# A change to a kernel

A Trainium2 kernel in raw Bass. Each change is traced through the code before it is run; then its result is given, and at the end why.

## The inputs

From the reference program:

~~~python
D_MODEL = 1024
BATCH = 1
SEQ = 1024
DEPTH = 1
PLE_DIM = 256
D_MIX = D_MODEL
GLA_WIDTH = D_MIX // 2
GDN_WIDTH = D_MIX - GLA_WIDTH
GLA_HEADS = 4
GLA_DV = GLA_WIDTH // GLA_HEADS
GLA_DK = GLA_DV // 2
GLA_GATE_RANK = 16
GLA_GATE_NORM = 16.0
GDN_HEADS = 4
GDN_DK = GDN_WIDTH // GDN_HEADS
GDN_DV = GDN_WIDTH // GDN_HEADS
GDN_QKV = 2 * GDN_HEADS * GDN_DK + GDN_HEADS * GDN_DV
CONV_WIDTH = 4
CHUNK = 64
N_EXPERTS = 32
TOP_K = 4
D_FF = D_MODEL
SWIGLU_LIMIT = 7.0
SWIGLU_ALPHA = 1.702
MOE_BLOCK = 128
EPS = 1e-6
IN_SPLITS = (GLA_HEADS * GLA_DK, GLA_HEADS * GLA_DK, GLA_WIDTH, GLA_WIDTH, GLA_GATE_RANK,
             GDN_QKV, GDN_WIDTH, GDN_HEADS, GDN_HEADS)
D_IN = 2 * GLA_HEADS * GLA_DK + 2 * GLA_WIDTH + GLA_GATE_RANK + GDN_QKV + GDN_WIDTH + 2 * GDN_HEADS
kernel_name = 'hybrid_gla_gdn_moe_ple_block'
_drawn_inputs = setup_inputs
def setup_inputs(seed: int = 0) -> dict:
    key = jax.random.key(seed)
    ks = jax.random.split(key, 24)
    f32 = jnp.float32
    def nrm(k, shape, scale):
        return jax.random.normal(k, shape, f32) * scale
    def gain(k, shape):
        return 1.0 + 0.02 * jax.random.normal(k, shape, f32)
    dt = jnp.exp(jax.random.uniform(ks[9], (DEPTH, GDN_HEADS), f32, math.log(1e-3), math.log(1e-1)))
    return {
        'x': nrm(ks[0], (BATCH, SEQ, D_MODEL), 1.0),
        'p': nrm(ks[1], (DEPTH, BATCH, SEQ, PLE_DIM), 1.0),
        'g_mix': gain(ks[2], (DEPTH, D_MODEL)),
        'w_in': nrm(ks[3], (DEPTH, D_MODEL, D_IN), D_MODEL ** -0.5),
        'w_gla_gate': nrm(ks[4], (DEPTH, GLA_GATE_RANK, GLA_HEADS * GLA_DK), GLA_GATE_RANK ** -0.5),
        'b_gla_gate': nrm(ks[5], (DEPTH, GLA_HEADS * GLA_DK), 0.1),
        'g_gla_out': gain(ks[6], (DEPTH, GLA_DV)),
        'w_conv': nrm(ks[7], (DEPTH, CONV_WIDTH, GDN_QKV), CONV_WIDTH ** -0.5),
        'gdn_a_log': jnp.log(jax.random.uniform(ks[8], (DEPTH, GDN_HEADS), f32, 1.0, 16.0)),
        'gdn_dt_bias': dt + jnp.log(-jnp.expm1(-dt)),
        'g_gdn_out': gain(ks[10], (DEPTH, GDN_DV)),
        'w_out': nrm(ks[11], (DEPTH, D_MIX, D_MODEL), D_MIX ** -0.5),
        'g_moe': gain(ks[12], (DEPTH, D_MODEL)),
        'w_router': nrm(ks[13], (DEPTH, D_MODEL, N_EXPERTS), D_MODEL ** -0.5),
        'b_router': nrm(ks[14], (DEPTH, N_EXPERTS), 0.01),
        'w_gate_up': nrm(ks[15], (DEPTH, N_EXPERTS, D_MODEL, 2 * D_FF), D_MODEL ** -0.5),
        'b_gate_up': nrm(ks[16], (DEPTH, N_EXPERTS, 2 * D_FF), 0.01),
        'w_down': nrm(ks[17], (DEPTH, N_EXPERTS, D_FF, D_MODEL), D_FF ** -0.5),
        'b_down': nrm(ks[18], (DEPTH, N_EXPERTS, D_MODEL), 0.01),
        'g_ple_in': gain(ks[19], (DEPTH, D_MODEL)),
        'w_ple_gate': nrm(ks[20], (DEPTH, D_MODEL, D_MODEL), D_MODEL ** -0.5),
        'w_ple_proj': nrm(ks[21], (DEPTH, PLE_DIM, D_MODEL), PLE_DIM ** -0.5),
        'g_ple_post': gain(ks[22], (DEPTH, D_MODEL)),
        'g_final': gain(ks[23], (D_MODEL,)),
    }
def setup_inputs(seed=0):
    import zlib
    import numpy as np
    out = dict(_drawn_inputs(seed))
    spreads = {}
    factors = {'b_gate_up': 8.0,
     'b_down': 8.0,
     'g_ple_in': 21.683,
     'g_ple_post': 21.101,
     'g_final': 8.476}
    for name, (base, spread) in spreads.items():
        noise = np.random.default_rng([zlib.crc32(name.encode()), seed]).standard_normal(out[name].shape)
        drawn = base * np.exp(spread * noise) if base else spread * noise
        out[name] = jnp.asarray(drawn.astype(out[name].dtype))
    for name, factor in factors.items():
        out[name] = (out[name] * factor).astype(out[name].dtype)
    return out
~~~

## The kernel

This version passes the check below. Parts that the changes do not touch are left out, as marked.

~~~python
from contextlib import ExitStack, contextmanager
import numpy as np
import concourse.bass as bass
from concourse import mybir
F32 = mybir.dt.float32
F32R = mybir.dt.float32r
BF16 = mybir.dt.bfloat16
I32 = mybir.dt.int32
U32 = mybir.dt.uint32
ALU = mybir.AluOpType
ACT = mybir.ActivationFunctionType
AX = mybir.AxisListType
P = 128
T, D = 1024, 1024
NT, KT = T // P, D // P
C = 64
NC = T // C
NH = 4
GK = 64
# ... lines 20 to 22 left out
HALF = 512
# ... lines 24 to 27 left out
ROUNDS = -(-T // CAP)
# ... lines 29 to 33 left out
K_ID, K_TRI, K_CHUNK, K_HALF, K_STRICT, K_ONES, K_LEVEL = 0, 128, 256, 384, 640, 768, 896
# ... lines 35 to 41 left out
def constants():
    i = np.arange(P)
    same = (i[:, None] // C) == (i[None, :] // C)
# ... lines 45 to 48 left out
    for r in range(2):
        k[:, K_HALF + r * P:K_HALF + (r + 1) * P] = (i[:, None] // C) == r
# ... lines 51 to 73 left out
IN_PIECES += [(kind, j) for kind in ("gv", "gr", "dz") for j in range(NH)] + [("gqk", 2), ("gqk", 3)]
Y, GN, BETA, BN, EBN, KDS, BKE, SP, AB = range(9)
def project(nc, g, sem):
# ... lines 77 to 79 left out
    BANKS, RING_W = 4, 3
    SMALL, FIRST_QKV, FIRST_BACK = KINDS.index(("small", 0)), KINDS.index(("qkv", 0)), KINDS.index(("gv", 0))
    last_unit = {i: UNITS.index((i, 1)) for i in range(len(KINDS))}
    BACK = [u for u, (i, _) in enumerate(UNITS) if KINDS[i][0] in ("gv", "gr", "dz")]
    with ExitStack() as ph:
        def sb(name, shape, dt=F32):
            return ph.enter_context(nc.sbuf_tensor(name, shape, dt))
        n_hi, n_lo = sb("n_hi", [P, KT, T], F32R), sb("n_lo", [P, KT, T], F32R)
        w = sb("w_in_pieces", [P, 2, D])
        w_hi, w_lo = sb("w_in_hi", [P, RING_W, D], F32R), sb("w_in_lo", [P, RING_W, D], F32R)
        work = sb("project_work", [P, 6, T + 4])
# ... lines 91 to 94 left out
        ps = ph.enter_context(nc.psum_tensor("project_psum", [P, 8, HALF], F32))
# ... lines 96 to 110 left out
        ident = g.k[:, K_ID:K_ID + P]
# ... lines 112 to 115 left out
        acc = [work[:, 2 + i, 0:T] for i in range(2)]
        sg = work[:, 4, 0:T]
        sq = [work[:, 5, 0:T], work[:, 4, 0:T]]
        rt = [work[:, 2, 0:T], work[:, 3, 0:T]]
        glrT = across[0:40].rearrange("p a c -> p (a c)")
        soft = [work[:, 4 + i, 0:T] for i in range(2)]
        starts = work[:, 5, 0:T]
        rows = [work[:, i, 0:HALF] for i in range(2)]
# ... lines 124 to 156 left out
        def _(pool):
            for n, u in enumerate(BACK):
                i, h = UNITS[u]
                kind, j = KINDS[i]
                if kind == "gv":
# ... lines 162 to 166 left out
                with nc.allow_non_contiguous_dma(reason="the 128 columns of one head"):
                    pool.dma_start(dst.rearrange("(t p) d -> p t d", p=P)[:, 4 * h:4 * h + 4, j * P:(j + 1) * P],
                                   rows[n % 2].rearrange("p (t c) -> p t c", t=4)).then_inc(rows_out[n % 2], 16)
# ... lines 170 to 172 left out
        def _(pe):
            def turn_tile(t):
                pe.wait_ge(scaled, t + 1)
                for q in range(2):
# ... lines 177 to 179 left out
                    for i in range(4):
                        k = 4 * q + i
                        mm = pe.transpose(ps[:, q, i * P:(i + 1) * P], xs[t % 2][:, k * P:(k + 1) * P], ident)
                    mm.then_inc(turned, 1)
            def unit(u):
                i, h = UNITS[u]
                bank, cols = 2 + u % BANKS, slice(h * HALF, (h + 1) * HALF)
# ... lines 187 to 190 left out
                mm = split_product(pe, ps[:, bank, :], lambda k: w_hi[:, i % RING_W, k * P:(k + 1) * P], lambda k: w_lo[:, i % RING_W, k * P:(k + 1) * P],
# ... lines 192 to 212 left out
            def turn_back(n):
# ... lines 214 to 221 left out
                for t in range(4):
                    mm = pe.transpose(ps[:, 6 + n % 2, t * P:(t + 1) * P], across[:, n % 2, t * P:(t + 1) * P], ident)
# ... lines 224 to 254 left out
        def _(act):
# ... lines 256 to 298 left out
            def keep_back(n):
# ... lines 300 to 302 left out
                if n < 2 * NH:
                    if n >= 2:
                        act.wait_ge(rows_out[n % 2], 16 * (n // 2))
                    act.copy(rows[n % 2], ps[:, 6 + n % 2, :]).then_inc(gv_kept, 1)
# ... lines 307 to 334 left out
            for u, (i, h) in enumerate(UNITS):
# ... lines 336 to 338 left out
                cols = slice(h * HALF, (h + 1) * HALF)
                if kind == "gqk":
                    act.activation(g.gqkT[:, j, cols], src, ACT.Copy,
                                   scale=GK ** -0.5 if j < 2 else 1.0).then_inc(emptied, 1)
# ... lines 343 to 385 left out
        def _(dve):
            dve.memset(g.eps[:], EPS).then_inc(g.setup_done, 1)
            def keep_lo(t):
                for q in range(2):
                    ks, cols = slice(4 * q, 4 * q + 4), slice(t * P, (t + 1) * P)
# ... lines 391 to 415 left out
            def gate_running_sums():
# ... lines 417 to 425 left out
                dve.memset(starts.rearrange("p (c i) -> p c i", i=C)[:, :, 0:1], 0.0).then_inc(reset_done, 1)
# ... lines 427 to 453 left out
            for j in range(NQKV):
                for tap in range(TAPS):
                    col = g.par[:, R_CONV + tap * NQKV + j:R_CONV + tap * NQKV + j + 1]
                    seen = raw[j % 2][:, tap:tap + T]
# ... lines 458 to 473 left out
                dve.reciprocal(rt[j % 2], rt[j % 2]).then_inc(l2_inv, 1)
                dve.wait_ge(l2_inv, j + 1)
                dve.scalar_tensor_tensor(out=g.qkvT[:, j, :], in0=g.qkvT[:, j, :], scalar=P ** -0.5 if j < NH else 1.0,
                                         in1=rt[j % 2], op0=ALU.mult, op1=ALU.mult).then_inc(l2_done, 1)
            def gate_product(m):
                n = 2 * NH + m
                dve.wait_ge(gate_sig, m + 1)
                dve.wait_ge(rows_out[n % 2], 16 * (n // 2))
                dve.tensor_tensor(rows[n % 2], ps[:, 6 + n % 2, :], gsig[n % 2], ALU.mult).then_inc(gate_kept, 1)
            ahead = FIRST_BACK + 3
            for j in range(6):
                l2_scale(j)
                if j % 2 == 1:
                    split(ahead + j // 2)
            for m in range(4 * NH):
                if m % 2 == 0 and ahead + 3 + m // 2 < len(KINDS):
                    split(ahead + 3 + m // 2)
                if m < 2:
                    l2_scale(6 + m)
                gate_product(m)
def w_in_pieces(w_in):
    first = {"gqk": C_GQK, "qkv": C_QKV, "gv": C_GV, "gr": C_GR, "dz": C_DZ}
    small = np.zeros((D, P), np.float32)
    small[:, 0:16], small[:, 32:40] = w_in[0, :, C_GLR:C_GLR + 16], w_in[0, :, C_DAB:C_DAB + 8]
    cols = [small if kind == "small" else w_in[0, :, first[kind] + j * P:first[kind] + (j + 1) * P] for kind, j in IN_PIECES]
    return np.ascontiguousarray(np.concatenate(cols, axis=1).reshape(KT, P, -1, P).transpose(2, 1, 0, 3).reshape(-1, P, D))
def gla(nc, g, sem):
    STEPS = [("diag", p) for p in range(2)] + [(l, p) for l in range(LEVELS) for p in range(2)]
    with ExitStack() as ph:
        def sb(name, shape, dt=F32):
            return ph.enter_context(nc.sbuf_tensor(name, shape, dt))
        b = g.b
        A = sb("gla_scores", [P, NH, NT, C])
        cut = sb("gla_level_masks", [P, 1 + LEVELS, C])
# ... lines 508 to 514 stand in the diff
        stat = sb("gla_stat", [P, 2, NT, NH])
        gate = sb("gla_gate_in", [P, 2, HALF])
        on = sb("gla_out_normed", [P, 2, HALF])
        ps = ph.enter_context(nc.psum_tensor("gla_psum", [P, 8, HALF], F32))
        gv_in, gate_in = sem("gv_in"), [sem(f"gate_in{i}") for i in range(2)]
        zeroed, decay_done, q_done, k_done = sem("zeroed"), sem("level_decay"), sem("q_level"), sem("k_level")
        masks_done, q_dist, k_dist = sem("level_masks"), sem("q_distance"), sem("k_distance")
        score_done, kept = sem("scores"), sem("scores_kept")
        edge_exp, chunk_exp, qe_done, last_dist, kd_done = sem("edge_exp"), sem("chunk_exp"), sem("q_decayed"), sem("last_dist"), sem("k_decayed")
        k_turned, k_natural, added, state_done = sem("k_turned"), sem("k_natural"), sem("state_added"), sem("state_done")
        out_done, squares, roots, inverses, normed, o_turned, o_kept = (sem(n) for n in ("out", "out_squares", "out_roots", "out_inverse", "out_normed", "out_turned", "out_kept"))
        ident = g.k[:, K_ID:K_ID + P]
        block = ph.enter_context(nc.Block())
        def bank_of(step, parity):
            return 2 * (step % 4) + parity
        def halves(ap, level):
            m = 1 << level
            v = ap.rearrange("p (a i) -> p a i", i=2 * m)
            return v[:, :, 0:m], v[:, :, m:2 * m]
        def middle(level, p):
            m = 1 << level
            return b[:, p, :].rearrange("p (a i) -> p a i", i=2 * m)[:, :, m - 1:m].to_broadcast([P, T // (2 * m), m])
        @block.sync
        def _(sp):
            sp.dma_start(g.gv[:], g.gv_dram.rearrange("(t p) d -> p t d", p=P)).then_inc(gv_in, 16)
            for t in range(NT):
                if t >= 2:
                    sp.wait_ge(normed, NH * (t - 1))
                sp.dma_start(gate[:, t % 2, :], g.gates_dram[0].rearrange("(t p) d -> t p d", p=P)[t]).then_inc(gate_in[t % 2], 16)
# ... lines 544 to 550 stand in the diff
                level, p = STEPS[n]
                if n >= 4:
                    pool.wait_ge(q_done, n - 3)
                    pool.wait_ge(k_done, n - 3)
                pool.tensor_tensor(halves(dist[:, n % 2, :], level)[0], middle(level, p), halves(b[:, p, :], level)[0], ALU.subtract).then_inc(k_dist, 1)
            k_distance(2)
            k_distance(3)
            for n in range(2, len(STEPS)):
                level, p = STEPS[n]
                pool.wait_ge(decay_done, n - 1)
# ... lines 561 to 567 stand in the diff
                    k_distance(n + 2)
        @block.tensor
        def _(pe):
            for n, (level, p) in enumerate(STEPS):
                if n >= 2:
                    pe.wait_ge(q_done, n - 1)
                    pe.wait_ge(k_done, n - 1)
                if n >= 4:
                    pe.wait_ge(kept, 2 * (n - 3))
                for parity in range(2):
                    rows = slice(GK * parity, GK * (parity + 1))
                    for c in range(NC):
                        t, r = c // 2, c % 2
                        cols = slice(c * C, (c + 1) * C)
                        kk, qq = (g.gqkT[rows, 2 + p, cols], g.gqkT[rows, p, cols]) if level == "diag" else (K[rows, n % 2, cols], Q[rows, n % 2, cols])
                        mm = pe.matmul(ps[C * r:C * (r + 1), bank_of(n, parity), t * C:(t + 1) * C], kk, qq, start=True, stop=True)
                    mm.then_inc(score_done, 1)
            for q in range(4):
                p, half = q // 2, q % 2
                pe.wait_ge(kd_done, p + 1)
                pe.wait_ge(kept, 2 * len(STEPS))
                for i in range(4):
# ... lines 590 to 596 stand in the diff
                    pe.wait_ge(k_natural, 4)
                    pe.wait_ge(gv_in, 16)
                if c >= 4:
                    pe.wait_ge(state_done, 2 * (c - 3))
                for h in range(NH):
                    p, e = h // 2, h % 2
# ... lines 603 to 608 stand in the diff
                    pe.wait_ge(o_kept, t - 1)
# ... lines 610 to 635 stand in the diff
                act.wait_ge(q_dist, n - 1)
                act.wait_ge(k_dist, n - 1)
                act.activation(dist[:, n % 2, :], dist[:, n % 2, :], ACT.Exp, scale=1.0 / 16).then_inc(decay_done, 1)
            act.wait_ge(q_done, len(STEPS) - 2)
            act.wait_ge(k_done, len(STEPS) - 2)
            for p in range(2):
                act.activation(dist[:, p, :], b[:, p, :], ACT.Exp, scale=1.0 / 16).then_inc(chunk_exp, 1)
            act.activation(dec[:], b[:].rearrange("p a (c i) -> p a c i", i=C)[:, :, :, C - 1], ACT.Exp, scale=1.0 / 16).then_inc(chunk_exp, 1)
            for p in range(2):
                act.wait_ge(last_dist, p + 1)
                act.activation(Q[:, p, :], Q[:, p, :], ACT.Exp, scale=1.0 / 16).then_inc(chunk_exp, 1)
            for t in range(NT):
                act.wait_ge(out_done, t + 1)
                for h in range(NH):
                    act.activation(dist[:, 0, h * P:(h + 1) * P], ps[:, 4 + t % 2, h * P:(h + 1) * P], ACT.Square,
                                   accum_out=stat[:, 0, t, h:h + 1]).then_inc(squares, 1)
                act.wait_ge(squares, NH * (t + 1))
                act.activation(stat[:, 1, t, :], stat[:, 0, t, :], ACT.Sqrt, scale=1.0 / P, bias=g.eps[:, 0:1]).then_inc(roots, 1)
                if t >= 1:
                    act.wait_ge(o_turned, t)
                    act.activation(g.mixA[:, :, (t - 1) * P:t * P], ps[:, 6 + (t - 1) % 2, :].rearrange("p (h c) -> p h c", h=NH),
                                   ACT.Copy, scale=g.par[:, R_GLA:R_GLA + 1]).then_inc(o_kept, 1)
            act.wait_ge(o_turned, NT)
            act.activation(g.mixA[:, :, (NT - 1) * P:T], ps[:, 6 + (NT - 1) % 2, :].rearrange("p (h c) -> p h c", h=NH),
                           ACT.Copy, scale=g.par[:, R_GLA:R_GLA + 1]).then_inc(o_kept, 1)
        @block.vector
        def _(dve):
            def q_distance(n):
                level, p = STEPS[n]
                if n >= 4:
                    dve.wait_ge(q_done, n - 3)
                    dve.wait_ge(k_done, n - 3)
                dve.tensor_tensor(halves(dist[:, n % 2, :], level)[1], halves(b[:, p, :], level)[1], middle(level, p), ALU.subtract).then_inc(q_dist, 1)
            def q_level(n):
                level, p = STEPS[n]
                dve.wait_ge(decay_done, n - 1)
                if n >= 4:
                    dve.wait_ge(score_done, 2 * (n - 1))
                dve.tensor_tensor(halves(Q[:, n % 2, :], level)[1], halves(g.gqkT[:, p, :], level)[1], halves(dist[:, n % 2, :], level)[1],
                                  ALU.mult).then_inc(q_done, 1)
            def keep(n):
                level, p = STEPS[n]
                mask = cut[:, 0 if level == "diag" else 1 + level, :]
                for parity in range(2):
                    dve.wait_ge(score_done, 2 * n + parity + 1)
                    dve.copy_predicated(A[:, 2 * p + parity], mask.bitcast(I32).unsqueeze(1).to_broadcast([P, NT, C]),
                                        ps[:, bank_of(n, parity), :].rearrange("p (t c) -> p t c", t=NT)).then_inc(kept, 1)
            q_distance(2)
            q_distance(3)
            for r in range(2):
                rows, cols = slice(C * r, C * (r + 1)), slice(C * r, C * (r + 1))
                dve.tensor_copy(cut[rows, 0, :], g.k[rows, K_ID:K_ID + P][:, cols]).then_inc(masks_done, 1)
# ... lines 688 to 694 stand in the diff
                    q_level(n + 2)
                if n + 4 < len(STEPS):
                    q_distance(n + 4)
            for p in range(2):
                v = b[:, p, :].rearrange("p (a i) -> p a i", i=C)
                dve.wait_ge(score_done, 2 * len(STEPS))
                dve.tensor_tensor(Q[:, p, :].rearrange("p (a i) -> p a i", i=C), v[:, :, C - 1:C].to_broadcast([P, NC, C]), v,
# ... lines 702 to 724 stand in the diff
                dve.wait_ge(gate_in[t % 2], 16 * (t // 2 + 1))
                if t >= 2:
                    dve.wait_ge(o_turned, t - 1)
                for h in range(NH):
# ... lines 729 to 734 stand in the diff
            return ph.enter_context(nc.sbuf_tensor("dn_" + name, shape, dt))
        G = NH * P
        E_ = sb("pair_decay", [P, NT, G])
        LT = sb("lower_T", [P, NT, G])
        inv_T = sb("inv_T", [P, NT, G])
        inv = sb("inv", [P, NT, G])
        aqk = sb("scores_T", [P, NT, G])
        bk = sb("beta_k", [P, NT, G])
        tmp = sb("tmp", [P, 6, G])
        small, decS = g.small, g.decS
        S = sb("state", [P, 2, G])
        stat = sb("stat", [P, 2, NT, NH])
        ps = ph.enter_context(nc.psum_tensor("dn_psum", [P, 8, HALF], F32))
        wT, u = E_, LT
        ident, tri = g.k[:, K_ID:K_ID + P], g.k[:, K_TRI:K_TRI + P]
        def heads(ap):
            return ap.rearrange("p (h c) -> p h c", h=NH)
        def over(ap):
            return ap.unsqueeze(2).to_broadcast([P, NH, P])
        gate_in = [sem(f"gate_in{i}") for i in range(2)]
        scaled, rows_done, kq_done, kv_turned = sem("scaled_triangles"), sem("rows"), sem("kk_qk"), sem("kv_turned")
        row_exp, apart, pair_exp, prod, masked, qd_done, nat_done, v_done = (sem(n) for n in (
            "row_exp", "apart", "pair_exp", "products", "scores_masked", "q_decayed", "k_natural", "v_natural"))
        cut0, inv0, first_turned, first_kept = sem("first_cut"), sem("inv_T_first"), sem("first_turned"), sem("first_kept")
        cut, x_done, x_kept, z_done, z_used, t_done, t_kept = (sem(n) for n in (
            "cut", "x_done", "x_kept", "z_done", "z_used", "inv_turned", "inv_kept"))
        sol_done, w_kept, u_kept = sem("sol_done"), sem("w_kept"), sem("u_kept")
        s_zero, ws_done, delta_done, upd_done, s_decayed, s_done = (sem(n) for n in (
            "state_zero", "ws_done", "delta", "update", "state_decayed", "state"))
        out_done, squares, roots, inverses, normed, o_turned, o_kept = (sem(n) for n in (
            "out", "out_squares", "out_roots", "out_inverse", "out_normed", "out_turned", "out_kept"))
        ROWS, BROW, KK, QK, KN, VN, TURN = 0, 1, 2, 3, 4, 5, 6
        STEPS = [(l, t) for l in range(1, LEVELS) for t in range(NT)]
        NORM_GATE, NORM_ON = [4, 5], [2, 3]
        block = ph.enter_context(nc.Block())
        @block.sync
        def _(sp):
            sp.wait_ge(w_kept, NT)
            for t in range(NT):
                if t >= 2:
                    sp.wait_ge(normed, NH * (t - 1))
                sp.dma_start(tmp[:, NORM_GATE[t % 2], :], g.gates_dram[1].rearrange("(t p) d -> t p d", p=P)[t]).then_inc(gate_in[t % 2], 16)
        @block.gpsimd
        def _(pool):
            pool.memset(S[:, 0, :], 0.0).then_inc(s_zero, 1)
            for t in range(NT):
# ... lines 781 to 788 left out
                pool.tensor_tensor(heads(inv_T[:, t, :]), ident.unsqueeze(1).to_broadcast([P, NH, P]), heads(tmp[:, 5, :]),
# ... lines 790 to 798 left out
            for c in range(NC - 1):
# ... lines 800 to 804 left out
                pool.tensor_tensor(heads(S[:, (c + 1) % 2, :]), heads(S[:, c % 2, :]), over(decS[:, r, t, :]), ALU.mult).then_inc(s_decayed, 1)
        @block.tensor
        def _(pe):
            def mm4(bank, lhs, rhs, **kw):
                for h in range(NH):
                    mm = pe.matmul(ps[:, bank, h * P:(h + 1) * P], lhs(h), rhs(h), start=True, stop=True)
                return mm
            ones = g.k[:, K_ONES:K_ONES + P]
            for t in range(NT):
                cols = slice(t * P, (t + 1) * P)
# ... lines 815 to 828 left out
                for bank, at in ((KN, NH), (VN, 2 * NH)):
                    for h in range(NH):
                        mm = pe.transpose(ps[:, bank, h * P:(h + 1) * P], g.qkvT[:, at + h, cols], ident)
                    mm.then_inc(kv_turned, 1)
            for t in range(NT):
# ... lines 834 to 836 left out
                for h in range(NH):
                    mm = pe.transpose(ps[:, TURN + t % 2, h * P:(h + 1) * P], inv_T[:, t, h * P:(h + 1) * P], ident)
# ... lines 839 to 842 left out
            for s in range(N + 2):
# ... lines 844 to 860 left out
                if s >= 2 and STEPS[s - 2][0] < LEVELS - 1:
# ... lines 862 to 866 left out
                    for h in range(NH):
                        mm = pe.transpose(ps[:, 4 + q % 2, h * P:(h + 1) * P], part(inv_T[:, t, :], h), ident)
                    mm.then_inc(t_done, 1)
            for t in range(NT):
                cols = slice(t * P, (t + 1) * P)
# ... lines 872 to 880 left out
            def turn_out(t):
                pe.wait_ge(normed, NH * (t + 1))
                if t >= 1:
                    pe.wait_ge(o_kept, t)
                for h in range(NH):
                    mm = pe.transpose(ps[:, 6, h * P:(h + 1) * P], part(tmp[:, NORM_ON[t % 2], :], h), ident)
                mm.then_inc(o_turned, 1)
            for c in range(NC):
                t, r = c // 2, c % 2
                rows = slice(C * r, C * (r + 1))
                cols = slice(t * P + C * r, t * P + C * (r + 1))
# ... lines 892 to 900 left out
                state = S[:, c % 2, :]
                for h in range(NH):
                    mm = pe.matmul(ps[rows, c % 2, h * P:(h + 1) * P], wT[:, t, h * P + C * r:h * P + C * (r + 1)], part(state, h),
                                   start=True, stop=True)
                mm.then_inc(ws_done, 1)
                if r == 0 and t >= 2:
                    pe.wait_ge(normed, NH * (t - 1))
                for h in range(NH):
                    mm = pe.matmul(ps[rows, 4 + t % 2, h * P:(h + 1) * P], g.qkvT[:, h, cols], part(state, h),
                                   start=(h == 0), stop=False, skip_group_check=True)
                pe.wait_ge(delta_done, c + 1)
                if c < NC - 1:
                    if c >= 2:
                        pe.wait_ge(s_done, c - 1)
                    for h in range(NH):
                        mm = pe.matmul(ps[:, 2 + c % 2, h * P:(h + 1) * P], g.qkvT[rows, NH + h, t * P:(t + 1) * P],
                                       tmp[rows, t % 2, h * P:(h + 1) * P], start=True, stop=True)
                    mm.then_inc(upd_done, 1)
                if r == 0 and t >= 2:
                    turn_out(t - 2)
                if r == 1:
                    pe.wait_ge(masked, NT)
                    for h in range(NH):
                        mm = pe.matmul(ps[:, 4 + t % 2, h * P:(h + 1) * P], part(aqk[:, t, :], h), part(tmp[:, t % 2, :], h),
                                       start=False, stop=(h == NH - 1), skip_group_check=True)
                    mm.then_inc(out_done, 1)
            turn_out(NT - 2)
            turn_out(NT - 1)
        @block.scalar
        def _(act):
# ... lines 931 to 964 left out
            def keep_out(t):
                act.wait_ge(o_turned, t + 1)
                act.activation(g.mixB[:, :, t * P:(t + 1) * P], heads(ps[:, 6, :]), ACT.Copy, scale=g.par[:, R_GDN:R_GDN + 1]).then_inc(o_kept, 1)
            for t in range(NT):
                act.wait_ge(out_done, t + 1)
# ... lines 970 to 978 left out
        def _(dve):
            def scale(t):
                for slot, what, by in ((0, tri, GN), (1, ident, BETA)):
# ... lines 982 to 986 left out
            for t in range(NT):
                cols = slice(t * P, (t + 1) * P)
# ... lines 989 to 1013 left out
            def norm_out(t):
# ... lines 1015 to 1018 left out
                if t >= 2:
                    dve.wait_ge(o_turned, t - 1)
                for h in range(NH):
                    cols = slice(h * P, (h + 1) * P)
                    dve.scalar_tensor_tensor(out=tmp[:, NORM_ON[t % 2], cols], in0=ps[:, 4 + t % 2, cols], scalar=stat[:, 1, t, h:h + 1],
                                             in1=tmp[:, NORM_GATE[t % 2], cols], op0=ALU.mult, op1=ALU.mult).then_inc(normed, 1)
            dve.wait_ge(u_kept, NT)
            dve.wait_ge(s_zero, 1)
            for c in range(NC):
                t, r = c // 2, c % 2
                rows = slice(C * r, C * (r + 1))
                dve.wait_ge(ws_done, c + 1)
                if r == 0 and t >= 2:
                    dve.wait_ge(out_done, t - 1)
                dve.tensor_tensor(tmp[rows, t % 2, :], u[rows, t, :], ps[rows, c % 2, :], ALU.subtract).then_inc(delta_done, 1)
                if c < NC - 1:
                    dve.wait_ge(s_decayed, c + 1)
                    dve.wait_ge(upd_done, c + 1)
                    dve.tensor_tensor(S[:, (c + 1) % 2, :], S[:, (c + 1) % 2, :], ps[:, 2 + c % 2, :], ALU.add).then_inc(s_done, 1)
# ... lines 1038 to 1040 left out
def route(nc, g, sem):
    with ExitStack() as ph:
        def sb(name, shape, dt=F32):
            return ph.enter_context(nc.sbuf_tensor("rt_" + name, shape, dt))
# ... lines 1045 to 1051 left out
        rows = xnT[:, 0:6]
# ... lines 1053 to 1059 left out
        ps = ph.enter_context(nc.psum_tensor("rt_psum", [P, 8, HALF], F32))
        ident = g.k[:, K_ID:K_ID + P]
# ... lines 1062 to 1065 left out
        proj, summed, squared, rooted, inv_done, normed = (sem(n) for n in ("projected", "summed", "squared", "rooted", "inverse", "normed"))
# ... lines 1067 to 1073 left out
        def _(sp):
# ... lines 1075 to 1081 left out
            sp.dma_start(rows[:, 0:4], g.b_gate_up.rearrange("a e (j c) -> (a e j) c", c=P).rearrange("(q r) c -> r q c", r=P)).then_inc(rows_in, 16)
            sp.dma_start(rows[:, 4:6], g.b_down.rearrange("a e (j c) -> (a e j) c", c=P).rearrange("(q r) c -> r q c", r=P)).then_inc(rows_in, 16)
            for i in range(8):
                sp.dma_start(ring_slot(g, i).rearrange("p (k n) -> p k n", k=KT), weight_source(g, 0, i)).then_inc(g.w_in_ring[i], 16)
            for t in range(NT):
# ... lines 1087 to 1089 left out
                if t >= 1:
                    sp.wait_ge(normed, t)
                    sp.dma_start(g.xn_dram.rearrange("(t p) d -> t p d", p=P)[t - 1], xn[:, (t - 1) % 2]).then_inc(xn_out[(t - 1) % 2], 16)
            sp.wait_ge(normed, NT)
# ... lines 1094 to 1097 left out
        def _(pe):
            def turn_biases():
                pe.wait_ge(rows_in, 32)
                for q in range(6):
                    mm = pe.transpose(ps[:, 6 + q // 4, (q % 4) * P:(q % 4 + 1) * P], rows[:, q], ident)
# ... lines 1103 to 1114 left out
            def turn_tile(t):
                pe.wait_ge(normed, t + 1)
                if t >= 1:
                    pe.wait_ge(kept, 2 * t)
                for q in range(2):
                    for i in range(4):
                        mm = pe.transpose(ps[:, 4 + q, i * P:(i + 1) * P], xn[:, t % 2, (4 * q + i) * P:(4 * q + i + 1) * P], ident)
# ... lines 1122 to 1176 left out
        def _(dve):
            dve.wait_ge(bc_in, 32)
            iota_e = g.k[:, K_E:K_E + E]
            def norm(t):
                dve.wait_ge(proj, t + 1)
                dve.wait_ge(x_in[t % 2], 16 * (t // 2 + 1))
                dve.tensor_tensor(g.h[:, t, :], ps[:, 2 * (t % 2):2 * (t % 2) + 2, :].rearrange("p a c -> p (a c)"), xt[:, t % 2],
                                  ALU.add).then_inc(summed, 1)
                dve.wait_ge(rooted, t + 1)
                dve.reciprocal(stat[:, 1, t:t + 1], stat[:, 1, t:t + 1]).then_inc(inv_done, 1)
                dve.wait_ge(inv_done, t + 1)
                dve.scalar_tensor_tensor(out=xn[:, t % 2], in0=g.h[:, t, :], scalar=stat[:, 1, t:t + 1], in1=gain[:],
                                         op0=ALU.mult, op1=ALU.mult).then_inc(normed, 1)
# ... lines 1190 to 1212 left out
            norm(0)
# ... lines 1214 to 1216 left out
            for t in range(NT):
                if t + 1 < NT:
                    norm(t + 1)
# ... lines 1220 to 1235 left out
class Experts:
    GATE_UP = [(0, 1), (2, 3)]
    DOWN = (4, 5)
    TURN, LIST = 6, 7
    def __init__(self, nc, g, sem, ph):
        self.nc, self.g = nc, g
        def sb(name, shape, dt=F32):
            return ph.enter_context(nc.sbuf_tensor("ex_" + name, shape, dt))
# ... lines 1244 to 1268 left out
        self.ps = ph.enter_context(nc.psum_tensor("ex_psum", [P, 8, HALF], F32))
# ... lines 1270 to 1291 left out
        self.ident = g.k[:, K_ID:K_ID + P]
# ... lines 1293 to 1296 left out
    def gather(self, pool, x, fill, narrow=False):
# ... lines 1298 to 1303 left out
        for rows, index, n in ((self.rows_a[:], self.list_a, 0), (self.rows_b[0:CAP - P, :], self.list_b, 1)):
            pool.indirect_dma_start(out=rows, out_offset=None, in_=self.g.xn_dram,
# ... lines 1306 to 1309 left out
        for width, lo, at in ((P, 0, 0),) if narrow else ((P, 0, 0), (CAP - P, P, 2)):
# ... lines 1311 to 1323 left out
        for width, to, at in ((P, self.list_a, 0), (CAP - P, self.list_b, 2)):
            with self.nc.allow_low_precision(reason="token numbers, summed in float32"):
                dve.tensor_reduce(to[0:width, 0:1], self.ps[0:width, self.LIST, at:at + 2], AX.X, ALU.add).then_inc(self.listed, 1)
    def dve_order(self, dve):
# ... lines 1328 to 1337 left out
        dve.memset(self.key[:, 0:1], float(2 * T * E)).then_inc(step, 1)
# ... lines 1339 to 1397 left out
    def pe_turn_x(self, pe, x, fill, q, narrow=False, skipped=0):
# ... lines 1399 to 1404 left out
        for i in range(2):
            k = 2 * q + i
            mm = pe.transpose(into[:, i * CAP:i * CAP + P], self.rows_a[:, k * P:(k + 1) * P], self.ident)
            if not narrow:
                mm = pe.transpose(self.turned_x_pair(q)[:, i * CAP + P:i * CAP + 2 * P], self.rows_b[:, k * P:(k + 1) * P], self.ident)
        mm.then_inc(self.turned, 1)
    def act_keep_x(self, act, x, fill, q, after, width=CAP):
# ... lines 1412 to 1414 left out
    def pe_gate_up(self, pe, m, fill_x, c, width):
# ... lines 1416 to 1419 left out
        for half, bank in ((0, gate_bank), (1, up_bank)):
# ... lines 1421 to 1423 left out
            for i in range(2):
                for k in range(KT):
                    mm = pe.matmul(self.ps[:, bank, i * CAP:i * CAP + width], w[:, k, i * P:(i + 1) * P], self.xT[:, k, 0:width],
# ... lines 1427 to 1451 left out
    def pe_down(self, pe, m, c, width):
        w = ring_slot(self.g, 8 + c).rearrange("p (k n) -> p k n", k=KT)
        bank = self.DOWN[c % 2]
        pe.wait_ge(self.g.w_in_ring[8 + c], 16 * m + 16)
        pe.wait_ge(self.yT_kept, 8 * m + 2 * c + 2)
        for k in range(KT):
            if c == 0 and k % 2 == 0:
                pe.wait_ge(self.h_done, 4 * m + k // 2 + 1)
            for i in range(2):
                mm = pe.matmul(self.ps[:, bank, i * CAP:i * CAP + width], w[:, k, i * P:(i + 1) * P], self.hT[:, k, 0:width],
                               start=(k == 0 and i == 0), stop=(k == KT - 1), skip_group_check=True)
# ... lines 1463 to 1469 left out
    def pe_turn_y(self, pe, fill, kept, q, narrow=False):
# ... lines 1471 to 1478 left out
        tokens = slice(0, P) if q < 2 else slice(P, CAP)
        n = P if q < 2 else CAP - P
        for i in range(4):
            mm = pe.transpose(self.ps[0:n, self.TURN, i * P:(i + 1) * P], self.yT[:, 4 * (q % 2) + i, tokens], self.ident)
# ... lines 1483 to 1498 left out
def experts(nc, g, sem):
    with ExitStack() as ph:
        x = Experts(nc, g, sem, ph)
        block = ph.enter_context(nc.Block())
        def rows(region):
# ... lines 1504 to 1511 left out
        def overflow(eng, body, start=None, end=None):
            most = eng.value_load(g.count[0:1, E:E + 1], min_val=0, max_val=T)
            with eng.If(most > CAP):
                n_reg = eng.alloc_register("n_" + str(eng.engine).split(".")[-1])
                eng.reg_mov(n_reg, 0)
                with eng.Fori(1, ROUNDS) as r:
                    if start is not None:
                        start(r)
                    with eng.Fori(0, E) as e:
                        count = eng.value_load(x.sorted_count[0:1, bass.ds(e, 1)], min_val=0, max_val=T)
# ... lines 1522 to 1528 left out
        def _(sp):
# ... lines 1530 to 1535 left out
            for first, end in ((0, NARROW + 1), (NARROW + 1, E - 1)):
                with sp.Fori(first, end) as e:
                    following = x.expert_at(sp, e + 1)
                    for i in range(12):
# ... lines 1540 to 1544 left out
                        if i == 7:
                            x.store(sp, 8 * e + 4, *rows(e), narrow=first > NARROW)
# ... lines 1547 to 1553 left out
            most = sp.value_load(g.count[0:1, E:E + 1], min_val=0, max_val=T)
# ... lines 1555 to 1557 left out
            for y in range(E - 1, E + 1):
                x.store(sp, 8 * y + 4, *rows(y), narrow=True)
            def body(n, r, e):
# ... lines 1561 to 1564 left out
                x.store(sp, 8 * n + 8 * (E + 1) + 4, *rows(r * E + e + 1))
# ... lines 1566 to 1700 left out
def finish(nc, g, sem):
    AHEAD = 2
    with ExitStack() as ph:
        def sb(name, shape, dt=F32):
            return ph.enter_context(nc.sbuf_tensor("fi_" + name, shape, dt))
        w_gate, w_proj, post, final = g.ple_weights
        w_hi, w_lo = sb("w_gate_hi", [P, KT, D], F32R), sb("w_gate_lo", [P, KT, D], F32R)
        y = [sb("rows", [P, TOPK, D]), g.ring_a[:, 0:2].rearrange("p s (k n) -> p (s k) n", n=D)]
        normed = g.ring_a[:, 2].rearrange("p (t n) -> p t n", n=D)
# ... lines 1710 to 1712 left out
        pT = sb("pT", [P, 2, T])
        junk = sb("junk", [P, D], BF16)
        stat = sb("stat", [P, 6, NT])
        ps = ph.enter_context(nc.psum_tensor("fi_psum", [P, 8, HALF], F32))
        ident = g.k[:, K_ID:K_ID + P]
# ... lines 1718 to 1728 left out
        def _(sp):
            sp.dma_start(pt[:], g.p.rearrange("a b (t p) d -> p (a b t) d", p=P)).then_inc(p_in, 16)
            for t in range(NT):
                sp.wait_ge(o_done, t + 1)
                sp.dma_start(out_dram[t], normed[:, t % 2]).then_inc(out_s[t % 2], 16)
# ... lines 1734 to 1736 left out
        def _(pool):
# ... lines 1738 to 1746 left out
            most = pool.value_load(g.count[0:1, E:E + 1], min_val=0, max_val=T)
# ... lines 1748 to 1754 left out
        def _(pe):
# ... lines 1756 to 1762 left out
            def turn(t):
                pe.wait_ge(mixed, TOPK * (t + 1))
                for q in range(2):
                    if t >= 1:
                        pe.wait_ge(h_lo_done, 2 * (t - 1) + q + 1)
                    for i in range(4):
                        mm = pe.transpose(ps[:, 6 + q, i * P:(i + 1) * P], g.h[:, t, (4 * q + i) * P:(4 * q + i + 1) * P], ident)
                    mm.then_inc(turned, 1)
            def gate(t):
# ... lines 1772 to 1777 left out
                for half in range(2):
                    if half == 1 and t + 1 < NT:
                        turn(t + 1)
                    cols = slice(half * HALF, (half + 1) * HALF)
# ... lines 1782 to 1785 left out
            for n in range(4):
                for i in range(4):
                    t, k = (n % 2) * 4 + i, n // 2
                    mm = pe.transpose(ps[:, n, i * P:(i + 1) * P], pt[:, t, k * P:(k + 1) * P], ident)
# ... lines 1790 to 1848 left out
        def _(dve):
# ... lines 1850 to 1864 left out
            def keep_lo(t):
                if t >= 2:
                    dve.wait_ge(gated, t - 1)
                for q in range(2):
                    ks = slice(4 * q, 4 * q + 4)
# ... lines 1870 to 1883 left out
            def norm(t):
                dve.wait_ge(o_root, t + 1)
                dve.reciprocal(stat[:, 5, t:t + 1], stat[:, 5, t:t + 1]).then_inc(o_inv, 1)
                dve.wait_ge(o_inv, t + 1)
                if t >= 2:
                    dve.wait_ge(out_s[t % 2], 16 * (t // 2))
                dve.scalar_tensor_tensor(out=normed[:, t % 2], in0=g.h[:, t, :], scalar=stat[:, 5, t:t + 1], in1=final,
                                         op0=ALU.mult, op1=ALU.mult).then_inc(o_done, 1)
# ... lines 1892 to 1904 left out
            for t in range(NT):
# ... lines 1906 to 1913 left out
                norm(t)
# ... lines 1915 to 1919 left out
def program(nc, arrays, out):
# ... lines 1921 to 1932 left out
    g.gates_dram = nc.dram_tensor("gates_dram", (2, T, HALF), F32).ap()
    g.gv_dram = nc.dram_tensor("gv_dram", (T, HALF), F32).ap()
    g.xn_dram = nc.dram_tensor("xn_dram", (T, D), F32).ap()
    g.y_dram = nc.dram_tensor("y_dram", (Y_FIRST + (ROUNDS - 1) * Y_ROUND, D), F32).ap()
    with ExitStack() as ctx:
        def sb(name, shape, dt=F32):
            return ctx.enter_context(nc.sbuf_tensor(name, shape, dt))
# ... lines 1940 to 1945 left out
        with ExitStack() as mixed:
            with ExitStack() as mixers:
# ... lines 1948 to 1951 left out
                g.qkvT = mixers.enter_context(nc.sbuf_tensor("qkvT", [P, NQKV, T], F32))
                with ExitStack() as gl:
                    g.gqkT = gl.enter_context(nc.sbuf_tensor("gqkT", [P, 4, T], F32))
                    g.b = gl.enter_context(nc.sbuf_tensor("gla_b", [P, 2, T], F32))
                    with stage_signals(nc, "project") as sem:
                        project(nc, g, sem)
                    g.gv = gl.enter_context(nc.sbuf_tensor("gv", [P, NT, HALF], F32))
                    g.mixA = mixed.enter_context(nc.sbuf_tensor("mixed_gla", [P, NH, T], F32, side="right"))
                    with stage_signals(nc, "gla") as sem:
                        gla(nc, g, sem)
                g.mixB = mixed.enter_context(nc.sbuf_tensor("mixed_delta", [P, NH, T], F32, side="right"))
# ... lines 1963 to 1986 left out
def kernel(**inputs):
# ... lines 1988 to 1999 left out
    out = nc.dram_tensor("out", (1, T, D), F32, kind="ExternalOutput").ap()
# ... lines 2001 to 2003 left out
~~~

## The check

Each version is built for the chip and then run in the instruction-level simulator with its race detector on. The run must end, and the outputs must be finite and agree with the reference within bounds. A version can fail by a data race, a semaphore race, a deadlock, NaN or inf, wrong values, a read of memory that it has not written, or a refusal by the build. The simulator fills memory that was never written with NaN and refuses most reads of bytes that still belong to an earlier tile.

## Change 1, to the kernel above

~~~diff
--- before.py
+++ after.py
@@ -508,7 +508,7 @@
         dist = sb("gla_dist", [P, 2, T])
         Q = sb("gla_q_level", [P, 2, T])
         K = sb("gla_k_level", [P, 2, T])
-        qe = sb("gla_q_decayed", [P, NH, T])
+        qe = sb("gla_q_decayed", [P, 2, T])
         kdn = sb("gla_k_decayed", [P, NT, 2 * P])
         S = sb("gla_states", [P, 2, NC, P])
         dec = sb("gla_chunk_decay", [P, 2, NC])
@@ -544,7 +544,6 @@
         @block.gpsimd
         def _(pool):
             pool.memset(A[:], 0.0).then_inc(zeroed, 1)
-            pool.memset(qe[:], 0.0).then_inc(zeroed, 1)
             pool.memset(S[:, :, 0, :], 0.0).then_inc(zeroed, 1)
             pool.memset(K[:], 0.0).then_inc(zeroed, 1)
             def k_distance(n):
@@ -561,7 +560,7 @@
                 if n >= 4:
                     pool.wait_ge(score_done, 2 * (n - 1))
                 else:
-                    pool.wait_ge(zeroed, 5)
+                    pool.wait_ge(zeroed, 4)
                 pool.tensor_tensor(halves(K[:, n % 2, :], level)[0], halves(g.gqkT[:, 2 + p, :], level)[0], halves(dist[:, n % 2, :], level)[0],
                                    ALU.mult).then_inc(k_done, 1)
                 if n + 2 < len(STEPS):
@@ -590,7 +589,7 @@
                     t = 4 * half + i
                     mm = pe.transpose(ps[:, q, i * P:(i + 1) * P], K[:, p, t * P:(t + 1) * P], ident)
                 mm.then_inc(k_turned, 1)
-            for c in range(NC - 1):
+            def update(c):
                 t, r = c // 2, c % 2
                 rows = slice(C * r, C * (r + 1))
                 if c == 0:
@@ -603,6 +602,25 @@
                     mm = pe.matmul(ps[GK * e:GK * (e + 1), c % 4, p * P:(p + 1) * P], kdn[rows, t, p * P + GK * e:p * P + GK * (e + 1)],
                                    g.gv[rows, t, h * P:(h + 1) * P], start=True, stop=True)
                 mm.then_inc(added, 1)
+            def output(t):
+                if t >= 1:
+                    pe.wait_ge(state_done, 2 * min(2 * t + 1, NC - 1))
+                else:
+                    pe.wait_ge(state_done, 2)
+                    pe.wait_ge(qe_done, 2)
+                if t >= 2:
+                    pe.wait_ge(normed, NH * (t - 1))
+                bank = 4 + t % 2
+                for h in range(NH):
+                    own = slice(GK * (h % 2), GK * (h % 2 + 1))
+                    for r in range(2):
+                        rows = slice(C * r, C * (r + 1))
+                        pe.matmul(ps[rows, bank, h * P:(h + 1) * P], A[rows, h, t, :], g.gv[rows, t, h * P:(h + 1) * P],
+                                  start=(h == 0), stop=False, skip_group_check=True)
+                    for r in range(2):
+                        mm = pe.matmul(ps[C * r:C * (r + 1), bank, h * P:(h + 1) * P], qe[own, h // 2, t * P + C * r:t * P + C * (r + 1)],
+                                       S[own, h // 2, 2 * t + r, :], start=False, stop=(h == NH - 1), skip_group_check=True)
+                mm.then_inc(out_done, 1)
             def turn_out(t):
                 pe.wait_ge(normed, NH * (t + 1))
                 if t >= 2:
@@ -610,26 +628,15 @@
                 for h in range(NH):
                     mm = pe.transpose(ps[:, 6 + t % 2, h * P:(h + 1) * P], on[:, t % 2, h * P:(h + 1) * P], ident)
                 mm.then_inc(o_turned, 1)
-            for t in range(NT):
-                if t >= 1:
-                    pe.wait_ge(state_done, 2 * min(2 * t + 1, NC - 1))
-                else:
-                    pe.wait_ge(state_done, 2)
-                    pe.wait_ge(qe_done, 4)
-                if t >= 2:
-                    pe.wait_ge(normed, NH * (t - 1))
-                bank = 4 + t % 2
-                for h in range(NH):
-                    for r in range(2):
-                        rows = slice(C * r, C * (r + 1))
-                        pe.matmul(ps[rows, bank, h * P:(h + 1) * P], A[rows, h, t, :], g.gv[rows, t, h * P:(h + 1) * P],
-                                  start=(h == 0), stop=False, skip_group_check=True)
-                        mm = pe.matmul(ps[C * r:C * (r + 1), bank, h * P:(h + 1) * P], qe[:, h, t * P + C * r:t * P + C * (r + 1)],
-                                       S[:, h // 2, 2 * t + r, :], start=False, stop=(h == NH - 1), skip_group_check=True)
-                mm.then_inc(out_done, 1)
-                if t >= 1:
-                    turn_out(t - 1)
-            turn_out(NT - 1)
+            for c in range(NC - 1):
+                update(c)
+                if c % 2 == 1:
+                    output((c - 1) // 2)
+                    if c >= 5:
+                        turn_out((c - 5) // 2)
+            output(NT - 1)
+            for t in range(NT - 3, NT):
+                turn_out(t)
         @block.scalar
         def _(act):
             for n in range(2, len(STEPS)):
@@ -688,7 +695,7 @@
                 dve.tensor_copy(cut[rows, 1:, :], g.k[rows, K_LEVEL:K_LEVEL + LEVELS * P].rearrange("p (l c) -> p l c", c=P)[:, :, cols]).then_inc(masks_done, 1)
             dve.memset(Q[:], 0.0).then_inc(zeroed, 1)
             dve.wait_ge(masks_done, 4)
-            dve.wait_ge(zeroed, 5)
+            dve.wait_ge(zeroed, 4)
             for n in range(len(STEPS)):
                 keep(n)
                 if n + 2 < len(STEPS):
@@ -702,23 +709,21 @@
                                   ALU.subtract).then_inc(last_dist, 1)
             for p in range(2):
                 dve.wait_ge(chunk_exp, p + 1)
-                for e in range(2):
-                    rows = slice(GK * e, GK * (e + 1))
-                    dve.tensor_tensor(qe[rows, 2 * p + e, :], g.gqkT[rows, p, :], dist[rows, p, :], ALU.mult).then_inc(qe_done, 1)
+                dve.tensor_tensor(qe[:, p, :], g.gqkT[:, p, :], dist[:, p, :], ALU.mult).then_inc(qe_done, 1)
                 dve.wait_ge(chunk_exp, 4 + p)
                 dve.tensor_tensor(K[:, p, :], g.gqkT[:, 2 + p, :], Q[:, p, :], ALU.mult).then_inc(kd_done, 1)
             for q in range(4):
                 p, half = q // 2, q % 2
                 dve.wait_ge(k_turned, q + 1)
                 dve.tensor_copy(kdn[:, 4 * half:4 * half + 4, p * P:(p + 1) * P], ps[:, q, :].rearrange("p (t c) -> p t c", t=4)).then_inc(k_natural, 1)
-            for c in range(NC - 1):
+            def state(c):
                 dve.wait_ge(added, c + 1)
                 if c >= 1:
                     dve.wait_ge(state_done, 2 * c)
                 for p in range(2):
                     dve.scalar_tensor_tensor(out=S[:, p, c + 1, :], in0=S[:, p, c, :], scalar=dec[:, p, c:c + 1],
                                              in1=ps[:, c % 4, p * P:(p + 1) * P], op0=ALU.mult, op1=ALU.add).then_inc(state_done, 1)
-            for t in range(NT):
+            def norm(t):
                 dve.wait_ge(roots, t + 1)
                 dve.reciprocal(stat[:, 1, t, :], stat[:, 1, t, :]).then_inc(inverses, 1)
                 dve.wait_ge(inverses, t + 1)
@@ -729,6 +734,12 @@
                     cols = slice(h * P, (h + 1) * P)
                     dve.scalar_tensor_tensor(out=on[:, t % 2, cols], in0=ps[:, 4 + t % 2, cols], scalar=stat[:, 1, t, h:h + 1],
                                              in1=gate[:, t % 2, cols], op0=ALU.mult, op1=ALU.mult).then_inc(normed, 1)
+            for c in range(NC - 1):
+                state(c)
+                if c >= 4 and c % 2 == 0:
+                    norm((c - 4) // 2)
+            norm(NT - 2)
+            norm(NT - 1)
 def delta(nc, g, sem):
     with ExitStack() as ph:
         def sb(name, shape, dt=F32):
~~~

### Trace

1. The hunks, in order.
- `qe` shrinks from `[P, NH, T]` to `[P, 2, T]`.
- The Pool memset of `qe` goes, with one `zeroed` increment.
- Pool waits `zeroed` 4 instead of 5.
- The PE state loop becomes `update(c)` (banks `c % 4`, `added`).
- New `output(t)`: banks 4 and 5, `qe_done` 2, both `A` matmuls first, then two `qe` matmuls on the `own` rows of `qe` and `S`.
- The PE order interleaves `update`, `output` and `turn_out` (banks 6 and 7).
- DVE waits `zeroed` 4.
- DVE writes `qe[:, p, :]` in one instruction per pair.
- The DVE loops become `state(c)` and `norm(t)`, interleaved.

2. Counts. `zeroed` now has three Pool increments (`A`, `S`, `K`) and one DVE increment (`Q`): total 4, so both waits need all of them. `qe_done` has one increment per `p`: total 2, the value `output(0)` waits for.

3. Is `qe` read unwritten? `dve.tensor_tensor(qe[:, p, :], g.gqkT[:, p, :], dist[:, p, :], ...)` covers 128 partitions and all T columns for p = 0, 1. Its inputs both start at partition 0 and `chunk_exp >= p + 1` guards `dist`. Head h = 2p + e reads `qe[own, p]` and `S[own, p, 2t + r]`, rows 64e to 64e + 63, where `update` puts that head's state through `ps[GK * e:...]`. The old zero padding selected the same rows, so the product is unchanged. `lhsT` and `rhs` share a start partition, 0 or 64.

4. Deadlock. PE order: u0, u1, o0, u2, u3, o1, u4, u5, o2, turn0, and so on to u13, o6, turn4, u14, o7, turn5 to turn7. DVE order: s0 to s4, n0, s5, s6, n1, and so on to s14, n5, n6, n7.
- o(t) needs s(2t): `state_done >= 2(2t + 1)`; for t = 7, 30, the total of 15 states.
- o2 needs n0, which follows s4 (u4 is issued earlier) and needs `roots` 1 from o0.
- n2 follows s8 and needs `o_turned >= 1`; turn0 precedes u6. o4 follows u9 and needs n2.
- ACT trip t waits `o_turned >= t` after its Sqrt. `roots` 3 needs trip 1 finished, so turn0, which needs only n0. turn2 (c = 9) needs n2 and `o_kept >= 1`, given in trip 1.
- n6 needs turn4 and `roots` 7 (trip 5 needs turn4). o7 needs n5, after s14. n7 needs turn5 and `roots` 8; turn5 follows o7 and needs n5 and `o_kept` 4.
No cycle forms.

5. ACT now overwrites `dist[:, 0, ...]` with squares early. The write waits `out_done >= 1`, and o0 waited `qe_done >= 2`, the last DVE reads of `dist`. Banks 4 and 5 were score banks; PE passed `kept >= 2 * len(STEPS)` before the key transposes. Both hazards are ordered.

6. Bank reuse across engines. o(t) waits n(t − 2) complete, which came after `roots`, which came after the squares. `turn_out(t)` waits `o_kept >= t - 1` before rewriting bank `6 + t % 2`. `update(c)` waits `state_done >= 2 * (c - 3)`. `state` reads banks 0 to 3 while `output` writes 4 or 5, so no two engines meet in a bank.

7. Written-bits. At h = 0 the `A` matmul r = 0 starts partitions 0–63 and r = 1 starts 64–127, different quadrants. The `qe` matmuls then add on columns 0–127. For h ≥ 1 the `A` matmuls find clear bits and overwrite, and `qe` adds. The values are right.

8. Row tiles inside `output`. Row position is the operand's start partition, column position the output's.
- A0: rows 0–63, output partitions 0–63.
- A1: rows 64–127, output 64–127.
- Even h: qe r0 uses rows 0–63, output 0–63; qe r1 uses rows 0–63, output 64–127.
- Odd h: qe r0 uses rows 64–127, output 0–63; qe r1 uses rows 64–127, output 64–127.
For h = 0, A1 (row tile 64) and qe r1 (row tile 0) write the same bank, quadrants and columns, with one matmul between them and no wait. For h = 1, A0 (row tile 0) and qe r0 (row tile 64) do the same on partitions 0–63. The last matmul of h = 0 (row 0, output 64–127) also sits two before A1 of h = 1 (row 64, same quadrants).

9. Does queue order separate them? The Trainium skill, "TensorE: Matmul & The Clock Gate", states that matmuls start and end in program order, yet those on different row groups run concurrently, a few nanoseconds apart. The Trainium skill, "PSUM — Partial Sum Buffer", states that different row tiles may not touch one bank at once, that software must synchronise them, and that two such writes of one tiling mode into one bank and quadrant raise the collision error. All four matmuls here are 64 by 64 tiles, one mode. The intervening matmul is itself another tile that can overlap, so it fences nothing. `output` has no wait between its first and last matmul.

10. Was this present before? The old `qe[:, h, ...]` matmul used all 128 rows, and the `A` matmuls of the two row tiles wrote different quadrants. The score loop sends the two row tiles to separate banks through `parity`. In `update`, consecutive chunks alternate row tile and take different banks `c % 4`. The printed old code never had two disjoint row tiles adjacent on one bank and quadrant; the narrowing to `own` introduces it.

11. Neighbours of the interleave. u1 (row 64, bank 1) precedes o0 in bank 4, and u2 (bank 2) follows; the banks differ. Transposes in `turn_out` use full rows and banks 6 and 7. SBUF use falls, so space is no concern.

12. Weighing. Counts, initialisation, ordering across engines, deadlock and accumulation bits all close. The one open fault is step 8: unsynchronised TensorE writes from row tiles 0 and 64 into bank 4, met in `output(0)` at h = 0 and on every tile after. The forecast is a PSUM bank conflict. A refusal at build time for the same pattern is the lesser alternative, and a pass would need the check to accept queue order across row tiles.

Verdict before the run: it fails with a data race (chance of passing: 25 in 100).

### Result

The version failed with a data race.

~~~text
PsumBankConflict: PSUM bank conflict (core 0): PE WRITE(gla_psum) and the earlier PE WRITE(gla_psum) both use PSUM bank 4, partitions 64-95, and nothing orders them: the earlier instruction is PE instruction #2059 and engine PE is only synchronized with PE instructions through #2053. PSUM collision: two Tensor Engine matmuls from different row tiles (stationary operands at SBUF partitions 64 and 0, tiling mode 64x64) write the same PSUM bank quadrant (partitions 64-127 and 64-127) without ordering. The PE array runs different row tiles of one tiling mode concurrently; on trn2 this is NRT error 1004 (PSUM_COLLISION) at 4 or more fp32 columns per matmul and silently wrong sums at 1-2 columns.
Prior Instruction I-3572 :  PE Matmult out=[dt.float32@gla_psum_set+264192:[[4096, 64], [1, 128]]] in=[dt.float32@gv_set+262144:[[4096, 64], [1, 128]], dt.float32@gla_scores_set+131072:[[2048, 64], [1, 64]]] start_tensor_calc=True stop_tensor_calc=False tile_size=(64, 64) tile_position=(64, 64) 
Current Instruction I-3574 :  PE Matmult out=[dt.float32@gla_psum_set+264192:[[4096, 64], [1, 128]]] in=[dt.float32@gla_states_set+128:[[4096, 64], [1, 128]], dt.float32@gla_q_decayed_set+64:[[2048, 64], [1, 64]]] start_tensor_calc=False stop_tensor_calc=False tile_size=(64, 64) tile_position=(0, 64) 
~~~

## Trying a fix

Step 8 found it: I-3572 is A1 at h = 0, row tile 64, and I-3574 is its qe r1, row tile 0, both on bank 4, partitions 64-127. A repair can order the two row tiles; with `output` grouped by row tile, one wait does it.

~~~diff
--- before.py
+++ after.py
@@ -523,4 +523,5 @@
         edge_exp, chunk_exp, qe_done, last_dist, kd_done = sem("edge_exp"), sem("chunk_exp"), sem("q_decayed"), sem("last_dist"), sem("k_decayed")
         k_turned, k_natural, added, state_done = sem("k_turned"), sem("k_natural"), sem("state_added"), sem("state_done")
+        low_done = sem("out_low_rows")
         out_done, squares, roots, inverses, normed, o_turned, o_kept = (sem(n) for n in ("out", "out_squares", "out_roots", "out_inverse", "out_normed", "out_turned", "out_kept"))
         ident = g.k[:, K_ID:K_ID + P]
@@ -612,14 +613,16 @@
                     pe.wait_ge(normed, NH * (t - 1))
                 bank = 4 + t % 2
-                for h in range(NH):
-                    own = slice(GK * (h % 2), GK * (h % 2 + 1))
-                    for r in range(2):
-                        rows = slice(C * r, C * (r + 1))
-                        pe.matmul(ps[rows, bank, h * P:(h + 1) * P], A[rows, h, t, :], g.gv[rows, t, h * P:(h + 1) * P],
-                                  start=(h == 0), stop=False, skip_group_check=True)
-                    for r in range(2):
-                        mm = pe.matmul(ps[C * r:C * (r + 1), bank, h * P:(h + 1) * P], qe[own, h // 2, t * P + C * r:t * P + C * (r + 1)],
-                                       S[own, h // 2, 2 * t + r, :], start=False, stop=(h == NH - 1), skip_group_check=True)
-                mm.then_inc(out_done, 1)
+                for e in range(2):
+                    own = slice(GK * e, GK * (e + 1))
+                    if e == 1:
+                        pe.wait_ge(low_done, t + 1)
+                    for h in range(NH):
+                        mm = pe.matmul(ps[own, bank, h * P:(h + 1) * P], A[own, h, t, :], g.gv[own, t, h * P:(h + 1) * P],
+                                       start=(e == 0 and h == 0), stop=False, skip_group_check=True)
+                        if h % 2 == e:
+                            for r in range(2):
+                                mm = pe.matmul(ps[C * r:C * (r + 1), bank, h * P:(h + 1) * P], qe[own, h // 2, t * P + C * r:t * P + C * (r + 1)],
+                                               S[own, h // 2, 2 * t + r, :], start=(h == 0 and r == 1), stop=(h == NH - 1), skip_group_check=True)
+                    mm.then_inc(low_done if e == 0 else out_done, 1)
             def turn_out(t):
                 pe.wait_ge(normed, NH * (t + 1))
~~~

All row-tile-0 writes end before `low_done` reaches t + 1, and row tile 64 starts only then; reuse of the bank follows `normed`. The new risk is the written-bits: partitions 64-127 are now cleared by the first `qe` matmul with r = 1, after which every other product adds or overwrites correctly. One semaphore is added and likely fits. The traced interleave stays the same, so a pass is expected unless the conflict hid another fault. Chance of passing: 88 in 100.

The patched version passed the check.

The run confirms that one wait per tile orders the two row tiles in the simulator, that `low_done` fits and that the moved `start` gives right sums; the patched version was not run on a chip. The patch cures the fault and gives up overlap between the row tiles inside `output`. "reuse of the bank follows `normed`" holds from t = 2; the first use of banks 4 and 5 follows `kept`.

## Why change 1 failed

Two row tiles of one tiling mode run concurrently, and software must order their writes to one bank quadrant; the Trainium skill, "PSUM — Partial Sum Buffer", gives the rule. Before the change the decayed-query matmul took all 128 rows, and the two `A` row tiles wrote different quadrants (partitions 0-63 and 64-127), so no two disjoint row tiles wrote one quadrant of the bank in `output`'s old loop. With 128 fp32 columns per matmul, message and skill page both give error 1004 on trn2; not run on a chip.

The trace in hindsight. Step 8 decided it, and step 9 supplied the rule. Step 12 names bank 4 alone for every tile; odd tiles meet the same fault in bank 5, since `bank = 4 + t % 2`. The result settles both doubts of step 12: the build accepted the kernel, and queue order is not accepted across row tiles. The patched version keeps the interleaved order and the packed `qe`, which supports steps 3 to 6 in the simulator. The h = 1 pairs of step 8 were not reached in the failing run; the wait on `low_done` orders them in the patched version.

To carry over. When a change narrows a matmul's contraction to a slice of the 128 partitions, or adds or reorders such matmuls, list the row tile and output quadrants of every matmul into that PSUM bank, and check that two different row tiles of one tiling mode never write one bank quadrant without something, such as a wait on the earlier one's completion, that orders them; queue order does not.
